# Transformer trunk with sparse attention, feed-forward, gated convolution and expert layers

A Trainium2 kernel in raw Bass, and a series of changes to it. Each change is traced through the code, then its result is given.

The kernel runs 288 tokens (256 prompt, 32 sample) through sparse attention, a feed-forward layer, a gated convolution and a mixture of experts, with each engine executing its own program. Most weights outside the expert loops arrive as tiles of `stream` in the 7 slots of `ring`; PE waits for such a tile with `wait_tile` and reports its release on `s_used`. PE writes results into the eight banks of `ps`, and the scalar and vector engines read them out into on-chip buffers such as `oT`, `actF` and `SS`. Counting semaphores order the engines: a producer increments one such as `s.ci`, `s.act` or `s.x`, and a consumer waits for the absolute count it needs. The expert loops use `Fori` with `e = e0 + NE * rnd`, so their counts keep growing across experts and rounds.

## The inputs

The reference program's inputs, by name, type and shape:

~~~text
x_prompt: float32 [1, 256, 1024]
x_sample: float32 [8, 4, 1024]
cache_cmp_kv: float32 [1, 80, 128, 2, 4, 64]
cache_sel_kv: float32 [1, 80, 128, 2, 4, 64]
cache_win_kv: float32 [1, 8, 512, 2, 4, 64]
state_conv: float32 [1, 8, 2, 1024]
page_table: int32 [8, 8]
c_prompt: float32 [1, 1024]
c_sample: float32 [8, 1024]
w_ada: float32 [2, 1024, 6144]
b_ada: float32 [2, 6144]
g_norm_mix: float32 [2, 1024]
g_norm_ffn: float32 [2, 1024]
g_norm_final: float32 [1024]
w_nsa_in: float32 [1, 1024, 2608]
w_nsa_out: float32 [1, 1024, 1024]
w_cmp_k: float32 [1, 32, 64, 64]
pe_cmp_k: float32 [1, 32, 64]
w_cmp_v: float32 [1, 32, 64, 64]
pe_cmp_v: float32 [1, 32, 64]
w_conv_in: float32 [1, 1024, 3072]
w_conv: float32 [1, 3, 1024]
w_conv_out: float32 [1, 1024, 1024]
w_ff_gu: float32 [1, 1024, 7168]
w_ff_down: float32 [1, 3584, 1024]
w_router: float32 [1, 1024, 8]
b_router: float32 [1, 8]
w_moe_gu: float32 [1, 8, 1024, 7168]
w_moe_down: float32 [1, 8, 3584, 1024]
~~~

## The kernel

This version passes the check below. Parts that the changes do not touch are left out, as marked.

~~~python
from contextlib import ExitStack
import concourse.bass as bass
from concourse import mybir
F32 = mybir.dt.float32
I32 = mybir.dt.int32
ALU = mybir.AluOpType
ACT = mybir.ActivationFunctionType
AX = mybir.AxisListType.X
D = 1024
DC = D // 128
SEQ = 256
NB, NT = 8, 4
NTOK = SEQ + NB * NT
HD = 64
FF = 3584
NE = 8
KVW = 256
PROJ = 2608
SCALE = HD ** -0.5
BIG = 1.0e30
EPS = 1e-6
RING = 7
SLOT = 2048
SLOTS_E = 128
TILES_E = 42
TOK = [(0, 128), (128, 128), (256, 32)]
CONSTS = [("ident", 128), ("causal", 256), ("rot", 128), ("ckcos", 32), ("cksin", 32), ("tcos", 24), ("tsin", 24),
# ... lines 28 to 30 left out
AT = {}
# ... lines 32 to 35 left out
NCONST = _o
class Count:
    def __init__(self, sem):
        self.sem, self.n = sem, 0
    def inc(self, ins):
        ins.then_inc(self.sem, 1)
        self.n += 1
    def wait(self, eng):
        eng.wait_ge(self.sem, self.n)
def trunk(nc, A, O):
    with ExitStack() as ctx:
        def sb(name, shape, dt=F32):
            return ctx.enter_context(nc.sbuf_tensor(name, shape, dt))
        def sem(name):
            return ctx.enter_context(nc.semaphore(name))
        ps = ctx.enter_context(nc.psum_tensor("ps", [128, 8, 512], F32))
# ... lines 52 to 75 left out
        def C(name, p=128):
            o, w = AT[name]
            return con[0:p, o:o + w]
# ... lines 79 to 93 left out
        TKV = work[:, 0:4096].rearrange("p (k g n) -> p k g n", k=2, g=2)
        TS = work[:, 4096:6144].rearrange("p (g n) -> p g n", g=2)
        TW = work[:, 6144:7168].rearrange("p (g n) -> p g n", g=2)
# ... lines 97 to 109 left out
        XT = work[:, 5376:6400].rearrange("p (c s) -> p c s", c=8)
# ... lines 111 to 117 left out
        DT = work[:, 13824:14112]
# ... lines 119 to 132 left out
        SS = attn[:, 0:1632]
        PT = attn[:, 1632:1632 + 1920].rearrange("p (k n) -> p k n", k=15)
# ... lines 135 to 145 left out
        N = {}
# ... lines 147 to 156 left out
        def quarter(w, r0, c0, kcs, width):
            return w[r0:r0 + 128 * kcs, c0:c0 + width].rearrange("(k p) n -> p k n", p=128)
        stream = []
        def pair(w, c0, width=512):
            for h in range(2):
                stream.append([(0, 128, quarter(w, 512 * h, c0, 4, width), 4)])
        for k in range(24):
            pair(A["w_ada"][k // 12], (k % 12) * 512)
        T_NSA = len(stream)
# ... lines 166 to 168 left out
        T_CACHE = len(stream)
# ... lines 170 to 177 left out
        T_WO = len(stream)
# ... lines 179 to 182 left out
        T_FU = len(stream)
# ... lines 184 to 186 left out
        T_FD = len(stream)
# ... lines 188 to 190 left out
        T_CI = len(stream)
# ... lines 192 to 194 left out
        T_CO = len(stream)
        for ch in range(2):
            pair(A["w_conv_out"][0], ch * 512)
        T_MOE = len(stream)
# ... lines 199 to 204 left out
        def wait_tile(pe, n):
            pe.wait_ge(s_slot[n % RING], need[n])
        def slot(n, kc=4):
            w = {4: 512, 8: 48}[kc]
            return ring[:, n % RING, 0:kc * w].rearrange("p (k n) -> p k n", k=kc)
        def dst_n(ap):
            n = 1
            for d_ in ap.shape[1:]:
                n *= d_
            return n
# ... lines 215 to 240 left out
        def turned(j, dst):
            np_, n = dst.shape[0], dst_n(dst)
            src = ps[0:np_, 4 + j % 2, 0:n]
            return src if len(dst.shape) == 2 else src.rearrange("p (k n) -> p k n", n=128)
# ... lines 245 to 288 left out
        def _(g):
# ... lines 290 to 298 left out
            for o_p, o_s, c0 in ((2, 3, 1024), (4, 5, 1536), (6, None, 2048)):
# ... lines 300 to 302 left out
                if o_s is not None:
                    g.dma_start(O[o_s][0].rearrange("b t k g d -> (b t) (k g d)"),
                                proj[0:32, 2, c0:c0 + 512]).then_inc(s.out, 16)
                    n += 1
                else:
                    for b in range(NB):
                        g.dma_start(O[7][0, b, 508:512].rearrange("t k g d -> t (k g d)"),
# ... lines 310 to 324 left out
        def _(a):
# ... lines 326 to 342 left out
            def norm(n):
                for c in range(DC):
                    a.wait_ge(s.x, 8 * n + c + 1)
                    if n and c == 0:
                        a.wait_ge(s.hS, n)
                    a.activation(nT[:, c, :], xT[:, c, :], ACT.Square).then_inc(s.sq, 1)
                a.wait_ge(s.ss, n + 1)
                if n:
                    a.wait_ge(s.rstd, n)
                a.activation(std[:], ps[:, 6, 0:NTOK], ACT.Sqrt, bias=C("eps"), scale=1.0 / D).then_inc(s.std, 1)
                if n < 4:
                    lay, v = n // 2, 3 * (n % 2)
                    a.wait_ge(s.xhat, n + 1)
                    a.wait_ge(s.mod, lay + 1)
                    for c in range(DC):
                        a.activation(hT[:, c, 0:SEQ], nT[:, c, 0:SEQ], ACT.Identity, bias=modT[:, lay, v, c, 0:1],
                                     scale=modT[:, lay, v + 1, c, 0:1]).then_inc(s.hP, 1)
            norm(0)
            for ct in range(5):
                a.wait_ge(s.prm, ct + 1)
                src, dst = ps[:, 3 * (ct % 2) + 1, :], proj[:, 1, ct * 512:ct * 512 + 512]
                for g2 in range(2 if ct < 2 else 1):
                    if ct < 2:
                        ins = a.activation(dst.rearrange("p (r g d) -> p g r d", r=4, g=2)[:, g2],
                                           src.rearrange("p (g r d) -> p g r d", g=2, r=4)[:, g2], ACT.Copy)
                    else:
                        ins = a.activation(dst, src, ACT.Copy)
                ins.then_inc(s.prA, 1)
# ... lines 371 to 373 left out
            for i in range(16):
# ... lines 375 to 378 left out
                elif i < 12:
                    dst = kTp[:, (i - 8) % 2, (i - 8) // 2, :]
                else:
                    dst = cTp[:, (i - 12) // 2, (i - 12) % 2, :]
                a.activation(dst, src, ACT.Copy).then_inc(s.trA, 1)
# ... lines 384 to 386 left out
            for i in range(34):
                if i < 32:
                    w = 128 * (i // 16 + 1)
                    a.wait_ge(s.nm, i + 1)
                    for k in range(2):
                        a.activation(Ssb[:, i % 3, k * w:k * w + w], Ssb[:, i % 3, k * w:k * w + w], ACT.Exp,
                                     bias=small[:, 8 * (i % 3) + 2 + k:8 * (i % 3) + 3 + k], scale=SCALE,
                                     accum_out=small[:, 8 * (i % 3) + 4 + k:8 * (i % 3) + 5 + k]).then_inc(s.e, 1)
                if i >= 2:
                    u = i - 2
# ... lines 397 to 404 left out
            for tau in range(4):
# ... lines 406 to 411 left out
                a.wait_ge(s.cnm, tau + 1)
                a.activation(SS[:, 1600:1632], s3[:, 64:96], ACT.Exp, bias=small[:, 33:34], scale=SCALE,
                             accum_out=small[:, 34:35]).then_inc(s.ce, 1)
                a.wait_ge(s.snm, tau + 1)
                for k, (lo, hi) in enumerate(((0, 1056), (1056, 1600))):
                    a.activation(SS[:, lo:hi], SS[:, lo:hi], ACT.Exp, bias=small[:, 38 + k:39 + k], scale=SCALE,
                                 accum_out=small[:, 40 + k:41 + k]).then_inc(s.se, 1)
                for j, dst, waits, np_ in evac[tau]["post"]:
                    if j % 2 == 0:
                        a.wait_ge(s.tp, j + 1)
                        for w_, v_ in waits:
                            a.wait_ge(w_, v_)
                        a.activation(dst, turned(j, dst), ACT.Copy).then_inc(s.teA, 1)
            norm(1)
            for m in range(28):
                a.wait_ge(s.gu, m + 1)
                if m >= 2:
                    a.wait_ge(s.act, m - 1)
                a.activation(sgF[:, m % 2, 0, :], ps[:, 2 * (m % 3), 0:NTOK], ACT.Exp, scale=-1.0).then_inc(s.eg, 1)
            norm(2)
            a.dma_start(strow, A["state_conv"][0].rearrange("b j d -> (b j) d")).then_inc(s.stT, 16)
            k = 0
            for B in range(24):
                wh, c = (B // 4) % 3, 4 * (B // 12) + B % 4
                if wh < 2:
                    a.wait_ge(s.ci, B + 1)
                    a.activation((bgT, cgT)[wh][:, c, :], ps[:, B % 6, 0:NTOK], ACT.Copy).then_inc(s.ciA, 1)
            norm(3)
            a.wait_ge(s.lgc, 1)
            a.activation(lg[:], lg[:], ACT.Exp).then_inc(s.le, 1)
            def experts(rnd):
                with a.Fori(0, NE) as e0:
                    e = e0 + NE * rnd
                    a.wait_ge(s.Xp, e * 3 + 1)
                    a.activation(XT[:, 0:4, :], ps[:, 4, :].rearrange("p (c s) -> p c s", c=4), ACT.Copy
                                 ).then_inc(s.XA, 1)
                    for j in range(7):
                        a.wait_ge(s.up, e * 7 + (j + 1))
                        if j == 0:
                            a.wait_ge(s.am, e * 7)
                        else:
                            a.wait_ge(s.am, e * 7 + j)
                        a.activation(eM, ps[:, 2 * (j % 2), :], ACT.Exp, scale=-1.0).then_inc(s.em, 1)
                        if j >= 1:
                            a.wait_ge(s.aT, e * 7 + j)
                            a.activation(actT[:, 4 * j - 4:4 * j, :],
                                         ps[:, 4 + (j - 1) % 2, :].rearrange("p (k s) -> p k s", k=4), ACT.Copy
                                         ).then_inc(s.aTc, 1)
                    a.wait_ge(s.aT, e * 7 + 7)
                    a.activation(actT[:, 24:28, :], ps[:, 4, :].rearrange("p (k s) -> p k s", k=4), ACT.Copy
                                 ).then_inc(s.aTc, 1)
                    a.wait_ge(s.y, e + 1)
                    a.activation(ysb[:, 0:512], ps[:, 6, :], ACT.Copy).then_inc(s.yA, 1)
            experts(0)
            a.wait_ge(s.cnt, 1)
            c = a.value_load(cnti[0:1, 0:1], min_val=0, max_val=NTOK)
            for rnd in (1, 2):
                with a.If(c > SLOTS_E * rnd):
                    experts(rnd)
            norm(4)
        @block.vector
        def _(v):
            ch = Count(s.dc)
            def link(ins):
                ch.inc(ins)
                ch.wait(v)
            link(v.memset(wbd[:], 0.0))
            v.memset(qbd[:], 0.0).then_inc(s.wbd0, 1)
            v.wait_ge(s.ec, 1)
            link(v.tensor_scalar_add(rowsCe, rowsCe, 1.0))
            link(v.reciprocal(rowsCe, rowsCe))
            v.tensor_tensor(rowsC, rowsC, rowsCe, ALU.mult).then_inc(s.cs, 1)
            v.wait_ge(s.rowsT, 1)
            v.tensor_copy(rowsT[:], ps[:, 7, 0:296]).then_inc(s.rowsTc, 1)
# ... lines 486 to 502 left out
            def norm(n):
                v.wait_ge(s.std, n + 1)
                v.reciprocal(rstd[:], std[:]).then_inc(s.rstd, 1)
                v.wait_ge(s.rstd, n + 1)
                v.tensor_tensor(nT[:], xT[:], rstd[:].unsqueeze(1).to_broadcast([128, DC, NTOK]),
                                ALU.mult).then_inc(s.xhat, 1)
                v.wait_ge(s.xhat, n + 1)
                if n < 4:
                    lay, k = n // 2, 3 * (n % 2)
                    nS = nT[:, :, SEQ:].rearrange("p c (b t) -> p c b t", t=NT)
                    hS = hT[:, :, SEQ:].rearrange("p c (b t) -> p c b t", t=NT)
                    for t in range(NT):
                        ins = v.tensor_tensor(nS[:, :, :, t], nS[:, :, :, t], modT[:, lay, k + 1, :, 1:9], ALU.mult)
                    link(ins)
                    for t in range(NT):
                        ins = v.tensor_tensor(hS[:, :, :, t], nS[:, :, :, t], modT[:, lay, k, :, 1:9], ALU.add)
                    ins.then_inc(s.hS, 1)
            def residual(lay, k, src):
                for c in range(DC):
                    y = src(c)
                    ys = small[:, 64 + 32 * (c % 2):96 + 32 * (c % 2)]
                    v.scalar_tensor_tensor(out=xT[:, c, 0:SEQ], in0=y[:, 0:SEQ], scalar=modT[:, lay, k, c, 0:1],
                                           in1=xT[:, c, 0:SEQ], op0=ALU.mult, op1=ALU.add)
                    link(v.tensor_tensor(ys.rearrange("p (b t) -> p b t", t=NT),
                                         y[:, SEQ:NTOK].rearrange("p (b t) -> p b t", t=NT),
                                         modT[:, lay, k, c, 1:9].unsqueeze(2).to_broadcast([128, NB, NT]), ALU.mult))
                    v.tensor_tensor(xT[:, c, SEQ:], xT[:, c, SEQ:], ys, ALU.add).then_inc(s.x, 1)
# ... lines 530 to 532 left out
            for ct in range(5):
                v.wait_ge(s.prm, ct + 1)
                for t in (0, 2):
                    m = TOK[t][1]
                    src, dst = ps[0:m, 3 * (ct % 2) + t, :], proj[0:m, t, ct * 512:ct * 512 + 512]
                    if ct < 2:
                        for g2 in range(2):
                            ins = v.tensor_copy(dst.rearrange("p (r g d) -> p g r d", r=4, g=2)[:, g2],
                                                src.rearrange("p (g r d) -> p g r d", g=2, r=4)[:, g2])
                    else:
                        ins = v.tensor_copy(dst, src)
                ins.then_inc(s.prD, 1)
# ... lines 545 to 547 left out
            for grp in range(2):
                for t, (_, m) in enumerate(TOK):
                    if grp == 0:
# ... lines 551 to 555 left out
                        parts = [(x1, x2, tv, co, si)]
                    else:
                        parts = []
                        for q_, c0 in enumerate((1536, 2048)):
# ... lines 560 to 583 left out
            for i in range(12):
                v.wait_ge(s.trA, i + 1)
                if i < 8:
                    gp, r = i // 4, i % 4
                    for g2 in range(2):
                        dst = qbd[64 * g2:64 * g2 + 64].rearrange("p b (g k r t) -> p b g k r t", g=2, k=2, r=4)
                        ins = v.tensor_copy(dst[:, :, gp, g2, r, :],
                                            ps[64 * g2:64 * g2 + 64, i % 6, SEQ:NTOK].rearrange("p (b t) -> p b t", t=NT))
                else:
                    ins = v.tensor_copy(kTn[:, (i - 8) % 2, (i - 8) // 2, :], ps[:, i % 6, SEQ:NTOK])
                ins.then_inc(s.trD, 1)
# ... lines 595 to 597 left out
            for kv in range(2):
                ins = v.tensor_scalar(cmpv[:, kv, 0:16], ps[:, 7, 16 + 16 * kv:32 + 16 * kv], peb[:, kv:kv + 1], None, ALU.add)
            ins.then_inc(s.ckP, 1)
            v.wait_ge(s.ckP, 1)
            v.wait_ge(s.rotP, 1)
            def rope_cmp(n, rot):
                co = C("ckcos")[:, 0:n].unsqueeze(1).to_broadcast([128, 2, n])
                si = C("cksin")[:, 0:n].unsqueeze(1).to_broadcast([128, 2, n])
                v2 = lambda x: x[:, 0:2 * n].rearrange("p (g n) -> p g n", g=2)
                v.tensor_tensor(v2(ckr), v2(cmpv[:, 0]), co, ALU.mult)
                link(v.tensor_tensor(v2(ckt), rot.rearrange("p (g n) -> p g n", g=2), si, ALU.mult))
                return v.tensor_tensor(v2(ckr), v2(ckr), v2(ckt), ALU.add)
# ... lines 610 to 619 left out
            ca, cm = (C(x).rearrange("p (t n) -> p t n", t=2) for x in ("cmpadd", "cmpmul"))
            mxc, smc = small[:, 96:112], small[:, 112:128]
            v.wait_ge(s.scP, 1)
            for t in range(2):
# ... lines 624 to 628 left out
                link(ins)
                link(v.tensor_reduce(mxc, s16, AX, ALU.max))
                v.tensor_tensor(s16, s16, mxc.unsqueeze(2).to_broadcast([128, 16, 8]), ALU.subtract).then_inc(s.scc, 1)
                v.wait_ge(s.sce, t + 1)
                link(v.tensor_tensor(s16, s16, cm[:, t].unsqueeze(1).to_broadcast([128, 16, 8]), ALU.mult))
                link(v.tensor_reduce(smc, s16, AX, ALU.add))
                link(v.tensor_scalar_max(smc, smc, 1e-30))
                link(v.reciprocal(smc, smc))
# ... lines 637 to 645 left out
            for i in range(35):
                if i < 32:
                    t = i // 16
                    w = 128 * (t + 1)
                    Sv = Ssb[:, i % 3, 0:2 * w].rearrange("p (k n) -> p k n", k=2)
                    mx, nm = small[:, 8 * (i % 3):8 * (i % 3) + 2], small[:, 8 * (i % 3) + 2:8 * (i % 3) + 4]
                    v.wait_ge(s.S, i + 1)
                    if i >= 3:
# ... lines 654 to 657 left out
                    v.wait_ge(s.Sev, i + 1)
                    link(v.tensor_reduce(mx, Sv, AX, ALU.max))
                    v.tensor_scalar_mul(nm, mx, -SCALE).then_inc(s.nm, 1)
                if 1 <= i < 33:
# ... lines 662 to 665 left out
                    Sv = Ssb[:, u % 3, 0:2 * w].rearrange("p (k n) -> p k n", k=2)
                    sm, rg = small[:, 8 * (u % 3) + 4:8 * (u % 3) + 6], small[:, 8 * (u % 3) + 6:8 * (u % 3) + 8]
                    v.wait_ge(s.e, 2 * (u + 1))
                    link(v.reciprocal(rg, sm))
# ... lines 670 to 676 left out
                    v.tensor_copy(oT[:, c, 128 * t:128 * t + 128], ps[:, 5 + (u // 2) % 2, 0:128]).then_inc(s.oP, 1)
            v.wait_ge(s.tlo, 1)
            evac = bank_moves()
            def move(j, dst, waits, np_):
                v.wait_ge(s.tp, j + 1)
                for w_, v_ in waits:
                    v.wait_ge(w_, v_)
                v.tensor_copy(dst, turned(j, dst)).then_inc(s.teD, 1)
            for tau in range(4):
                for idx, (j, dst, waits, np_) in enumerate(evac[tau]["pre"]):
                    if j % 2 == 1:
                        move(j, dst, waits, np_)
                    if idx in (7, 15):
                        b2 = idx // 8
                        b = 2 * tau + b2
                        v.wait_ge(s.cc, b + 1)
                        for kv in range(2):
                            ins = v.tensor_scalar(cmpv[:, kv, :], ps[:, 6, 64 * kv:64 * kv + 64], peb[:, kv:kv + 1],
                                                  None, ALU.add)
                        ins.then_inc(s.craw, 1)
                        v.wait_ge(s.craw, b + 1)
                        v.wait_ge(s.rotS, b + 1)
                        if b2 == 0 and tau:
                            v.wait_ge(s.pvS, tau)
                        v.tensor_copy(cvn[:, b2, :], ps[0:32, 6, 256:512])
                        rope_cmp(32, ps[:, 6, 128:192]).then_inc(s.ckS, 1)
                v.wait_ge(s.grow, tau + 1)
                gt = rank[:, 0, 0:48].rearrange("p (h b) -> p h b", b=3)
                link(v.tensor_tensor(gt, ps[:, 7, 384:432].rearrange("p (h b) -> p h b", b=3),
                                     C("rowhead").unsqueeze(2).to_broadcast([128, 16, 3]), ALU.mult))
                grow = small[:, 44:47]
                link(v.tensor_reduce(grow, gt.rearrange("p h b -> p b h"), AX, ALU.add))
                v.wait_ge(s.sx, tau + 1)
                link(v.tensor_copy(s3, ps[:, 3, 0:96]))
                link(v.tensor_reduce(small[:, 32:33], s3[:, 64:96], AX, ALU.max))
                v.tensor_scalar_mul(small[:, 33:34], small[:, 32:33], -SCALE).then_inc(s.cnm, 1)
                v.wait_ge(s.ce, tau + 1)
                link(v.reciprocal(small[:, 35:36], small[:, 34:35]))
                v.tensor_scalar(SS[:, 1600:1632], SS[:, 1600:1632], small[:, 35:36], None, ALU.mult).then_inc(s.pc, 1)
                nm_ = C("newmask").rearrange("p (t n) -> p t n", t=4)[:, tau]
                v.tensor_tensor(SS[:, 1056:1568], ps[:, 2, :], C("winmask"), ALU.add)
                link(v.tensor_tensor(SS[:, 1568:1600], s3[:, 32:64], nm_, ALU.add))
                link(v.tensor_reduce(small[:, 37:38], SS[:, 1056:1600], AX, ALU.max))
                v.wait_ge(s.imp, tau + 1)
                sc17 = small[:, 47:64]
                link(v.memset(sc17[:, 16:17], 0.0))
                link(v.tensor_reduce(sc17[:, 0:16], ps[:, 3, 96:128].rearrange("p (n c) -> p n c", c=2), AX, ALU.add))
                link(v.tensor_tensor(sc17, sc17, C("bonus"), ALU.add))
                rk = [rank[:, i, :].rearrange("p (j i) -> p j i", j=17) for i in range(2)]
                si_, sj_ = sc17.unsqueeze(1).to_broadcast([128, 17, 17]), sc17.unsqueeze(2).to_broadcast([128, 17, 17])
                v.tensor_tensor(rk[0], si_, sj_, ALU.is_gt)
                link(v.tensor_tensor(rk[1], si_, sj_, ALU.is_equal))
                link(v.tensor_tensor(rk[1], rk[1], C("before").rearrange("p (j i) -> p j i", j=17), ALU.mult))
                link(v.tensor_tensor(rk[0], rk[0], rk[1], ALU.add))
                out17 = small[:, 96:113]
                link(v.tensor_reduce(out17, rk[0], AX, ALU.add))
                link(v.tensor_scalar(out17, out17, 7.5, -BIG, ALU.is_gt, ALU.mult))
                v.tensor_tensor(SS[:, 0:1024].rearrange("p (j n) -> p j n", j=16),
                                ps[:, 0:2, :].rearrange("p a (j n) -> p (a j) n", n=64),
                                out17[:, 0:16].unsqueeze(2).to_broadcast([128, 16, 64]), ALU.add)
                link(v.scalar_tensor_tensor(out=SS[:, 1024:1056], in0=s3[:, 0:32], scalar=out17[:, 16:17], in1=nm_,
                                            op0=ALU.add, op1=ALU.add))
                link(v.tensor_reduce(small[:, 36:37], SS[:, 0:1056], AX, ALU.max))
                v.tensor_scalar_mul(small[:, 38:40], small[:, 36:38], -SCALE).then_inc(s.snm, 1)
                v.tensor_scalar(SS[:, 1600:1632], SS[:, 1600:1632], grow[:, 0:1], None, ALU.mult)
                v.wait_ge(s.se, 2 * (tau + 1))
                link(v.reciprocal(small[:, 42:44], small[:, 40:42]))
                link(v.tensor_tensor(small[:, 42:44], small[:, 42:44], grow[:, 1:3], ALU.mult))
                v.tensor_scalar(SS[:, 0:1056], SS[:, 0:1056], small[:, 42:43], None, ALU.mult)
                v.tensor_scalar(SS[:, 1056:1600], SS[:, 1056:1600], small[:, 43:44], None, ALU.mult).then_inc(s.Pf, 1)
                for j, dst, waits, np_ in evac[tau]["post"]:
                    if j % 2 == 1:
# ... lines 749 to 759 left out
            def from_wo(c):
                v.wait_ge(s.wo, c + 1)
                return ps[:, c % 6, :]
# ... lines 763 to 765 left out
            for m in range(28):
# ... lines 767 to 770 left out
                link(v.tensor_tensor(g_, t_, ps[:, 2 * (m % 3), 0:NTOK], ALU.mult))
                v.tensor_tensor(actF[:, m, :], g_, ps[:, 2 * (m % 3) + 1, 0:NTOK], ALU.mult).then_inc(s.act, 1)
            def from_dn(c):
                v.wait_ge(s.dn, c // 4 + 1)
                return ps[:, c, :]
# ... lines 776 to 781 left out
            for c in range(DC):
                B = 12 * (c // 4) + 8 + c % 4
                v.wait_ge(s.ci, B + 1)
                v.wait_ge(s.ciA, 8 * (c // 4) + 4 + c % 4 + 1)
                v.tensor_tensor(uP[:, c, 2:258], ps[:, B % 6, 0:SEQ], cgT[:, c, 0:SEQ], ALU.mult)
# ... lines 787 to 791 left out
                cS = ct_[:, SEQ:].rearrange("p (b t) -> p b t", t=NT)
                v.tensor_scalar(ct_[:, 0:SEQ], uP[:, c, 0:SEQ], w_convT[:, 0, c:c + 1], None, ALU.mult)
                link(v.tensor_scalar(cS, uS[:, c, :, 0:NT], w_convT[:, 0, c:c + 1], None, ALU.mult))
                for j in (1, 2):
                    v.scalar_tensor_tensor(out=ct_[:, 0:SEQ], in0=uP[:, c, j:j + SEQ], scalar=w_convT[:, j, c:c + 1],
                                           in1=ct_[:, 0:SEQ], op0=ALU.mult, op1=ALU.add)
                    link(v.scalar_tensor_tensor(out=cS, in0=uS[:, c, :, j:j + NT], scalar=w_convT[:, j, c:c + 1],
                                                in1=cS, op0=ALU.mult, op1=ALU.add))
                v.tensor_tensor(zT[:, c, :], ct_, bgT[:, c, :], ALU.mult).then_inc(s.z, 1)
            v.tensor_copy(tail[:, :, 0:2], uP[:, :, 256:258])
            for j in range(2):
# ... lines 803 to 807 left out
            def from_co(c):
                v.wait_ge(s.ci, 24 + c + 1)
                return ps[:, (24 + c) % 6, :]
            residual(1, 2, from_co)
# ... lines 812 to 826 left out
            link(v.tensor_tensor(rkA[:], rkA[:], rkB[:], ALU.add))
            link(v.tensor_reduce(selE, rkA[:], AX, ALU.add))
            link(v.tensor_scalar(selE, selE, 1.5, None, ALU.is_lt))
            v.tensor_tensor(selE, selE, C("valid").unsqueeze(2).to_broadcast([128, 3, 8]), ALU.mult).then_inc(s.sel, 1)
            v.wait_ge(s.sel, 1)
            link(v.tensor_reduce(mE[:, 0:3], lg[:], AX, ALU.max))
            v.tensor_tensor(lg[:], lg[:], mE[:, 0:3].unsqueeze(2).to_broadcast([128, 3, 8]), ALU.subtract).then_inc(s.lgc, 1)
            v.wait_ge(s.le, 1)
            link(v.tensor_tensor(cw, lg[:], selE, ALU.mult))
            link(v.tensor_reduce(mE[:, 4:7], cw, AX, ALU.add))
            link(v.tensor_scalar_max(mE[:, 4:7], mE[:, 4:7], 1e-30))
            link(v.reciprocal(mE[:, 8:11], mE[:, 4:7]))
            link(v.tensor_tensor(cw, cw, mE[:, 8:11].unsqueeze(2).to_broadcast([128, 3, 8]), ALU.mult))
            v.wait_ge(s.posT, 1)
            v.tensor_copy(pos, ps[:, 7, 32:56].rearrange("p (t e) -> p t e", t=3))
            link(v.tensor_reduce(mE[:, 12:13], ps[:, 7, 56:64], AX, ALU.max))
            v.tensor_copy(cnti[:], mE[0:1, 12:13]).then_inc(s.cnt, 1)
            for i in range(6):
# ... lines 845 to 849 left out
            LN = [0]
            def experts(rnd):
                with v.Fori(0, NE) as e0:
                    e = e0 + NE * rnd
                    K = 3 + 7 * 3
                    n = [0]
                    def mlink(ins):
                        ins.then_inc(s.mc, 1)
                        n[0] += 1
                        v.wait_ge(s.mc, e * K + n[0])
# ... lines 860 to 877 left out
                    for j in range(7):
# ... lines 879 to 882 left out
                        if j >= 2:
                            v.wait_ge(s.aT, e * 7 + (j - 1))
                        v.tensor_tensor(actM[:, j % 2, :], rM, ps[:, 2 * (j % 2) + 1, :], ALU.mult).then_inc(s.am, 1)
                    assert n[0] == K
                    v.wait_ge(s.y, e + 1)
# ... lines 888 to 908 left out
        def _(pe):
            ident = C("ident")
            def mm(out, l, r, k, n, **kw):
                return pe.matmul(out, l, r, start=(k == 0), stop=(k == n - 1), **kw)
# ... lines 913 to 943 left out
            def norm(n):
                for c in range(DC):
                    if n and c == 0:
                        pe.wait_ge(s.std, n)
                    pe.wait_ge(s.sq, 8 * n + c + 1)
                    ins = mm(ps[:, 6, 0:NTOK], C("ones"), nT[:, c, :], c, DC)
                ins.then_inc(s.ss, 1)
            def h_ready(n):
                pe.wait_ge(s.hP, 8 * (n + 1))
                pe.wait_ge(s.hS, n + 1)
# ... lines 954 to 1060 left out
            def bank_free():
                j = jb[0]
                if j >= 2:
                    pe.wait_ge(s.teA if j % 2 == 0 else s.teD, j // 2)
                jb[0] += 1
                return 4 + j % 2
            def copied(j):
                pe.wait_ge(s.teA, (j + 1) // 2)
                pe.wait_ge(s.teD, j // 2)
# ... lines 1070 to 1161 left out
            pe.wait_ge(s.oS, 4)
            def dense(n, mov, out, done, ntile=2):
                wait_tile(pe, n)
                wait_tile(pe, n + 1)
                for b in range(4):
                    o = out(b)
                    for kc in range(8):
                        ins = mm(o, slot(n + kc // 4)[:, kc % 4, 128 * b:128 * b + 128], mov(kc), kc, 8)
                        if b == 3 and kc == 3:
                            ins.then_inc(s_used, 1)
                    ins.then_inc(done, 1)
                    nd[done] = nd.get(done, 0) + 1
                pe.wait_ge(done, nd[done])
                pe.sem_inc(s_used, 1)
            nd = {}
            def wo_bank(ch):
                def f(b):
                    c = 4 * ch + b
                    if c >= 6:
                        pe.wait_ge(s.x, 8 + c - 5)
                    return ps[:, c % 6, 0:NTOK]
                return f
            for ch in range(2):
                dense(T_WO + 2 * ch, lambda kc: oT[:, kc, :], wo_bank(ch), s.wo)
            norm(1)
            h_ready(1)
            for j in range(7):
                n = T_FU + 4 * j
                for i in range(4):
                    wait_tile(pe, n + i)
                for b in range(4):
                    m = 4 * j + b
                    if m >= 3:
                        pe.wait_ge(s.act, m - 2)
                    for u in range(2):
                        for kc in range(8):
                            ins = mm(ps[:, 2 * (m % 3) + u, 0:NTOK],
                                     slot(n + 2 * u + kc // 4)[:, kc % 4, 128 * b:128 * b + 128], hT[:, kc, :], kc, 8)
                            if b == 3 and kc % 4 == 3 and (u, kc) != (1, 7):
                                ins.then_inc(s_used, 1)
                    ins.then_inc(s.gu, 1)
                pe.wait_ge(s.gu, 4 * j + 4)
                pe.sem_inc(s_used, 1)
            pe.wait_ge(s.act, 28)
            for ch in range(2):
                for i in range(7):
                    n = T_FD + 7 * ch + i
                    wait_tile(pe, n)
                    for kc in range(4):
                        m = 4 * i + kc
                        for b in range(4):
                            ins = mm(ps[:, 4 * ch + b, 0:NTOK], slot(n)[:, kc, 128 * b:128 * b + 128], actF[:, m, :], m, 28)
                    if i < 6:
                        ins.then_inc(s_used, 1)
                    else:
                        ins.then_inc(s.dn, 1)
                        pe.wait_ge(s.dn, ch + 1)
                        pe.sem_inc(s_used, 1)
            pe.wait_ge(s.x, 24)
            norm(2)
            h_ready(2)
            pe.wait_ge(s.stT, 16)
            for c in range(DC):
                ins = pe.transpose(ps[:, 7, 16 * c:16 * c + 16], strow[:, 128 * c:128 * c + 128], ident[0:16, 0:16])
            ins.then_inc(s.stc, 1)
            def ci_bank(B0):
                def f(b):
                    B = B0 + b
                    if B >= 6:
                        q = B - 6
                        if q >= 24:
                            pe.wait_ge(s.x, 24 + q - 24 + 1)
                        elif (q // 4) % 3 < 2:
                            pe.wait_ge(s.ciA, 8 * (q // 12) + 4 * ((q // 4) % 3) + q % 4 + 1)
                        else:
                            pe.wait_ge(s.u, 4 * (q // 12) + q % 4 + 1)
                    return ps[:, B % 6, 0:NTOK]
                return f
            for k in range(6):
                dense(T_CI + 2 * k, lambda kc: hT[:, kc, :], ci_bank(4 * k), s.ci)
            pe.wait_ge(s.z, 8)
            dense(T_CO, lambda kc: zT[:, kc, :], ci_bank(24), s.ci)
            pe.wait_ge(s.cz, 1)
            for c in range(DC):
                ins = pe.transpose(ps[0:18, 6 + c // 4, 128 * (c % 4):128 * (c % 4) + 128], tail[:, c, :], ident)
                if c % 4 == 3:
                    ins.then_inc(s.tailT, 1)
            dense(T_CO + 2, lambda kc: zT[:, kc, :], ci_bank(28), s.ci)
            pe.wait_ge(s.tailc, 2)
            norm(3)
            h_ready(3)
            pe.wait_ge(s.wrouter, 32)
            for t, (t0, m) in enumerate(TOK):
                for kc in range(DC):
                    ins = mm(ps[0:m, 7, 8 * t:8 * t + 8], hT[:, kc, t0:t0 + m], wr[:, kc, :], kc, DC)
            ins.then_inc(s.rt, 1)
            def to_tokens(src, base):
                for i in range(6):
                    t, h = i // 2, i % 2
                    t0, m = TOK[t]
                    for q in range(4):
                        ins = pe.transpose(ps[0:m, i, 128 * q:128 * q + 128], src[:, 4 * h + q, t0:t0 + m], ident)
                    ins.then_inc(s.hNt, 1)
            pe.wait_ge(s.x, 32)
            to_tokens(hT, 0)
            pe.wait_ge(s.sel, 1)
            for t in range(3):
                for k in range(t):
                    mm(ps[:, 7, 32 + 8 * t:40 + 8 * t], C("ones"), selE[:, k, :], k, t + 1)
                mm(ps[:, 7, 32 + 8 * t:40 + 8 * t], C("earlier"), selE[:, t, :], t, t + 1)
            for t in range(3):
                ins = mm(ps[:, 7, 56:64], C("ones"), selE[:, t, :], t, 3)
            ins.then_inc(s.posT, 1)
            pe.wait_ge(s.hNc, 6)
            pe.wait_ge(s.cnt, 1)
            def experts(rnd):
                with pe.Fori(0, NE) as e0:
                    e = e0 + NE * rnd
                    def tile_wait(i):
                        q = (T_MOE + i) % RING
                        pe.wait_ge(s_slot[q], e * (16 * TILES_E // RING) + (total[q] + 16 * (i // RING + 1)))
# ... lines 1283 to 1294 left out
                    def turn(j):
                        pe.wait_ge(s.am, e * 7 + (j + 1))
                        if j >= 2:
                            pe.wait_ge(s.aTc, e * 7 + (j - 1))
                        for q in range(4):
                            ins = pe.transpose(ps[:, 4 + j % 2, 128 * q:128 * q + 128],
                                               actM[:, j % 2, 128 * q:128 * q + 128], ident)
                        ins.then_inc(s.aT, 1)
                    for j in range(7):
                        if j >= 2:
                            pe.wait_ge(s.am, e * 7 + (j - 1))
                        for u in range(2):
                            for kc in range(8):
# ... lines 1308 to 1350 left out
def constants():
# ... lines 1352 to 1354 left out
    t["ident"][:] = np.eye(128)
    t["causal"][:, 128:] = np.where(p[None, :] <= p[:, None], 0.0, -BIG)
    d = p % 64
    for q in range(128):
# ... lines 1359 to 1363 left out
    cend = (np.arange(32) * 32 + 31).astype(np.float32)
    ang = (cend[:, None] * inv[None, :]).astype(np.float32)
    for q in range(128):
        if d[q] < 16:
            t["ckcos"][q] = np.cos(ang[:, d[q] % 8])
            t["cksin"][q] = np.sin(ang[:, d[q] % 8])
        else:
            t["ckcos"][q] = 1.0
    posn = np.stack([p, 128 + p, 1024 + p % 4], 1).astype(np.float32)
    ang = (posn[:, :, None] * inv).astype(np.float32)
    t["tcos"][:] = np.cos(ang).reshape(128, 24)
    t["tsin"][:] = np.sin(ang).reshape(128, 24)
    ce = np.arange(8) * 32 + 31
    for k in range(2):
        vis = ce[None, :] <= (128 * k + p)[:, None]
        t["cmpadd"][:, 8 * k:8 * k + 8] = np.where(vis, 0.0, -BIG)
        t["cmpmul"][:, 8 * k:8 * k + 8] = vis
    b2, gp, g2, r, tt = p // 64, (p // 32) % 2, (p // 16) % 2, (p // 4) % 4, p % 4
    key = (b2 * 2 + gp) * 8 + g2 * 4 + tt
    t["headsum"][:] = key[:, None] == key[None, :]
    t["bonus"][:, 0] = 5.0
    t["bonus"][:, 16] = 5.0
    t["winmask"][:] = np.where(np.arange(512)[None, :] >= tt[:, None], 0.0, -BIG)
    n = np.arange(32)
    for tau in range(4):
        ok = (n[None, :] // 4 == (2 * tau + b2)[:, None]) & (n[None, :] % 4 <= tt[:, None])
        t["newmask"][:, 32 * tau:32 * tau + 32] = np.where(ok, 0.0, -BIG)
        t["rowtok"][0:32, 128 * tau:128 * tau + 128] = n[:, None] == ((2 * tau + b2) * 4 + tt)[None, :]
    t["rowhead"][:] = np.arange(16)[None, :] == (gp * 8 + g2 * 4 + r)[:, None]
    j = np.arange(17)
    t["before"][:] = (j[None, :] < j[:, None]).reshape(1, 289)
# ... lines 1395 to 1405 left out
_INS = ["x_prompt", "x_sample", "cache_cmp_kv", "cache_sel_kv", "cache_win_kv", "state_conv", "page_table", "c_prompt",
# ... lines 1407 to 1409 left out
_OUTS = [(1, 256, 1024), (8, 4, 1024), (1, 1, 256, 2, 4, 64), (1, 8, 4, 2, 4, 64), (1, 1, 256, 2, 4, 64),
         (1, 8, 4, 2, 4, 64), (1, 1, 256, 2, 4, 64), (1, 8, 512, 2, 4, 64), (1, 1, 2, 1024), (1, 8, 2, 1024)]
def kernel(**inputs):
# ... lines 1413 to 1417 left out
    for name in _INS + ["consts"]:
        a = constants() if name == "consts" else _np.ascontiguousarray(inputs[name])
        arrays[f"in_{name}"] = a
        A[name] = nc.dram_tensor(f"in_{name}", a.shape, mybir.dt.from_np(a.dtype), kind="ExternalInput").ap()
    O = [nc.dram_tensor(f"out_{i}", sh, F32, kind="ExternalOutput").ap() for i, sh in enumerate(_OUTS)]
# ... lines 1423 to 1426 left out
~~~

## The check

Each version is built for the chip and then run in the instruction-level simulator with its race detector on. The run must end, and the outputs must be finite and agree with the reference within bounds. A version can fail by a data race (a PSUM bank conflict among them), a semaphore race, a deadlock, NaN or inf, wrong values, a read of memory that it has not written, or a refusal by the build. The simulator fills memory that was never written with NaN and refuses most reads of bytes that still belong to an earlier tile.

## Change 1, to the kernel above

~~~diff
--- before.py
+++ after.py
@@ -1209,6 +1209,7 @@
                     wait_tile(pe, n)
                     for kc in range(4):
                         m = 4 * i + kc
+                        pe.wait_ge(s.act, m + 1) if ch == 0 else None
                         for b in range(4):
                             ins = mm(ps[:, 4 * ch + b, 0:NTOK], slot(n)[:, kc, 128 * b:128 * b + 128], actF[:, m, :], m, 28)
                     if i < 6:
@@ -1246,7 +1247,6 @@
                 ins = pe.transpose(ps[0:18, 6 + c // 4, 128 * (c % 4):128 * (c % 4) + 128], tail[:, c, :], ident)
                 if c % 4 == 3:
                     ins.then_inc(s.tailT, 1)
-            dense(T_CO + 2, lambda kc: zT[:, kc, :], ci_bank(28), s.ci)
             pe.wait_ge(s.tailc, 2)
             norm(3)
             h_ready(3)
~~~

The change adds a `pe.wait_ge(s.act, m + 1)` before each group of `ch == 0` down-projection matmuls and removes the call `dense(T_CO + 2, ...)` with `ci_bank(28)`. Two things are to be checked: whether `s.act` reaches every count that the down-projection waits for, and whether `s.ci` and `s_used` reach every count that `from_co` and the `ring` loader wait for.

The added line waits for `m + 1`, which is at most 28, and `pe.wait_ge(s.act, 28)` already stands before `for ch in range(2)`. The vector engine increments `s.act` once for each of 28 values of `m`, and PE has issued all 28 `s.gu` increments ahead of that wait. The added waits are therefore met when PE reaches them.

`dense` increments `s.ci` four times a call. Six `T_CI` calls give 24 and `dense(T_CO, ...)` gives 28, the last printed increment left. `from_co(c)` waits for `24 + c + 1`, so `residual(1, 2, from_co)` completes c = 0 to 3, leaves `s.x` at 28 and stops at c = 4 on 29. In `norm(3)` the scalar engine waits for `s.x` 29 at c = 4, and PE waits for `s.sq` 29, which that scalar step would give.

Vector waits on PE, PE on scalar, scalar on vector. As a second fault `s_used` loses two increments, so tiles `T_CO + 2` and `T_CO + 3` are never reported to the loader; the `s.ci` stop needs no refill to occur.

Verdict: it deadlocks.

Result: the version deadlocked.

~~~text
DeadlockException: Deadlock detected!
simulate(): machine quiescent with 37 timeline(s) still parked — deadlock:
  core 0 I-11243: parked on DeviceAcquire { device: Engine { engine: PE, component: WAIT_STAGE }, role: OTHER, parts: DeviceParts { mask: 65535, mode: 0 } }
  core 0 I-11243: parked on SemWait { wait: SyncWait { sync_type: semaphore, id: 125, ant_name: Some("s_sq"), wait_mode: sem_ge_imm, wait_value: Some(29), wait_reg: None }, receive_overhead_ns: 29 }
  core 0 I-11245: parked on DeviceAcquire { device: Engine { engine: PE, component: WAIT_STAGE }, role: OTHER, parts: DeviceParts { mask: 65535, mode: 0 } }
  core 0 I-11247: parked on DeviceAcquire { device: Engine { engine: PE, component: WAIT_STAGE }, role: OTHER, parts: DeviceParts { mask: 65535, mode: 0 } }
[cut]
~~~

## Change 2, to the kernel above

~~~diff
--- before.py
+++ after.py
@@ -447,9 +447,7 @@
                                  ).then_inc(s.XA, 1)
                     for j in range(7):
                         a.wait_ge(s.up, e * 7 + (j + 1))
-                        if j == 0:
-                            a.wait_ge(s.am, e * 7)
-                        else:
+                        if j:
                             a.wait_ge(s.am, e * 7 + j)
                         a.activation(eM, ps[:, 2 * (j % 2), :], ACT.Exp, scale=-1.0).then_inc(s.em, 1)
                         if j >= 1:
~~~

The change removes the scalar engine's `s.am` wait at `j == 0` in `experts` and keeps the wait for later `j`. Two things are to be checked: whether the vector engine's last reads of `eM` for one expert are ordered before the next expert's first write of `eM`, and whether that order also holds across the `Fori` back edge and between rounds.

At `j == 6` the vector engine ends with the `actM` product that carries `.then_inc(s.am, 1)`, the same signal by which the kept waits free `eM` for later `j`. PE's `turn(6)` executes `pe.wait_ge(s.am, e * 7 + (j + 1))`, a wait for e * 7 + 7, before the transposes whose last one increments `s.aT`. After its `j` loop the scalar engine executes `a.wait_ge(s.aT, e * 7 + 7)` before it fills `actT[:, 24:28, :]`. It therefore leaves every expert with `s.am` at (e + 1) * 7, exactly the count that the removed wait asked of the next expert.

`e = e0 + NE * rnd` runs 0 to 7, then 8 to 15, then 16 to 23. Expert 7 ends on `s.aT` 56, and the removed wait of expert 8 asked for `s.am` 56. The `Fori` back edge and `a.If` belong to the same scalar program, so they follow that wait. A count above 256 is also above 128, so round 2 never follows a skipped round 1. For e = 0 the removed wait asked for 0.

Verdict: it passes the check.

Result: the version passed the check.

## Change 3, on top of change 2

This one passes the check and is taken as given; a later change starts from it.

~~~diff
--- before.py
+++ after.py
@@ -1207,6 +1207,7 @@
                     wait_tile(pe, n)
                     for kc in range(4):
                         m = 4 * i + kc
+                        pe.wait_ge(s.act, m + 1) if ch == 0 else None
                         for b in range(4):
                             ins = mm(ps[:, 4 * ch + b, 0:NTOK], slot(n)[:, kc, 128 * b:128 * b + 128], actF[:, m, :], m, 28)
                     if i < 6:
@@ -1215,6 +1216,8 @@
                         ins.then_inc(s.dn, 1)
                         pe.wait_ge(s.dn, ch + 1)
                         pe.sem_inc(s_used, 1)
+                if ch == 0:
+                    pe.wait_ge(s.act, 28)
             pe.wait_ge(s.x, 24)
             norm(2)
             h_ready(2)
~~~

## Change 4, on top of change 2

~~~diff
--- before.py
+++ after.py
@@ -1244,7 +1244,6 @@
                 ins = pe.transpose(ps[0:18, 6 + c // 4, 128 * (c % 4):128 * (c % 4) + 128], tail[:, c, :], ident)
                 if c % 4 == 3:
                     ins.then_inc(s.tailT, 1)
-            dense(T_CO + 2, lambda kc: zT[:, kc, :], ci_bank(28), s.ci)
             pe.wait_ge(s.tailc, 2)
             norm(3)
             h_ready(3)
~~~

The change removes the call `dense(T_CO + 2, ...)` with `ci_bank(28)`, which stood between the `tail` transposes and the wait on `s.tailc`. Two things are to be checked: whether `s.ci` reaches every count that `from_co` waits for in `residual(1, 2, from_co)`, and whether `s_used` accounts for every streamed tile before the slots of `ring` are refilled.

`dense` increments `done` once for each of 4 values of `b`, and the printed code raises `s.ci` only through it. The six `T_CI` calls bring it to 24 and `dense(T_CO, ...)` to 28. `from_co(c)` waits for `24 + c + 1`: 25 to 28 are there, 29 to 32 are not. The vector engine thus finishes c = 0 to 3 of `residual(1, 2, from_co)`, taking `s.x` from 24 to 28, and halts at c = 4.

The scalar engine's `norm(3)` then halts at c = 4 on `a.wait_ge(s.x, 8 * n + c + 1)`, which is 29. PE's `norm(3)` halts on `pe.wait_ge(s.sq, 8 * n + c + 1)`, also 29, and that comes from the halted scalar step. No printed `s.ci` increment lies behind PE's wait, so the three engines hold one another for good.

`pair` still appends four `T_CO` tiles to `stream`, while each `dense` call gives two `s_used` increments. The count therefore ends two short for `T_CO + 2` and `T_CO + 3`, a second fault that the `s.ci` halt does not need.

Verdict: it deadlocks.

Result: the version deadlocked.

~~~text
DeadlockException: Deadlock detected!
simulate(): machine quiescent with 37 timeline(s) still parked — deadlock:
  core 0 I-11212: parked on DeviceAcquire { device: Engine { engine: PE, component: WAIT_STAGE }, role: OTHER, parts: DeviceParts { mask: 65535, mode: 0 } }
  core 0 I-11212: parked on SemWait { wait: SyncWait { sync_type: semaphore, id: 125, ant_name: Some("s_sq"), wait_mode: sem_ge_imm, wait_value: Some(29), wait_reg: None }, receive_overhead_ns: 29 }
  core 0 I-11214: parked on DeviceAcquire { device: Engine { engine: PE, component: WAIT_STAGE }, role: OTHER, parts: DeviceParts { mask: 65535, mode: 0 } }
  core 0 I-11216: parked on DeviceAcquire { device: Engine { engine: PE, component: WAIT_STAGE }, role: OTHER, parts: DeviceParts { mask: 65535, mode: 0 } }
[cut]
~~~

## Change 5, on top of change 3

~~~diff
--- before.py
+++ after.py
@@ -1207,7 +1207,6 @@
                     wait_tile(pe, n)
                     for kc in range(4):
                         m = 4 * i + kc
-                        pe.wait_ge(s.act, m + 1) if ch == 0 else None
                         for b in range(4):
                             ins = mm(ps[:, 4 * ch + b, 0:NTOK], slot(n)[:, kc, 128 * b:128 * b + 128], actF[:, m, :], m, 28)
                     if i < 6:
~~~

The change removes the per-`m` `s.act` wait inside the `ch == 0` down-projection loop and leaves the other `s.act` waits in place. Two things are to be checked: whether all of `actF` that the `ch == 0` matmuls read is written before they start, and whether the vector and scalar reads of `ps` banks 0 to 3 end before those matmuls write there.

Each `actF[:, m, :]` is written by the vector instruction that carries `.then_inc(s.act, 1)`, once for each of 28 values of `m`. A count of 28 can stand only when all 28 slices are written. `pe.wait_ge(s.act, 28)` remains directly before `for ch in range(2)`, ahead of the first matmul that reads `actF`. The removed lines asked for 1 to 28 on that same semaphore, from the same engine, behind that wait, and no printed line lowers `s.act`; they held PE nowhere.

The `ch == 0` matmuls write banks 0 to 3, last holding gate and up for m = 27 (0 and 1) and m = 25 (2 and 3). The Trainium skill's PSUM page asks for order between engines on one bank and quadrant, reads included. The vector engine's gate read is finished by `link`, and its up read carries the increment, so 28 ends both. The scalar engine's `ACT.Exp` reads of banks 0 and 2 are ordered against PE by the wait for 28 in the version it starts from; waits already satisfied behind it added no order, so none is lost.

Verdict: it passes the check.

Result: the version passed the check.
